# A change to a kernel

A Trainium2 kernel in raw Bass. Each change is traced through the code before it is run; then its result is given, and at the end why.

## The inputs

From the reference program:

~~~python
D_MODEL = 1024
BATCH = 1
SEQ = 512
DEPTH = 1
N_Q_HEADS = 8
N_KV_HEADS = 2
HEAD_DIM = 64
ATTN_WIDTH = N_Q_HEADS * HEAD_DIM
WINDOW = 128
BLOCK = 128
CONV_WIDTH = D_MODEL - ATTN_WIDTH
CONV_K = 3
QKV_COLS = (N_Q_HEADS + 2 * N_KV_HEADS) * HEAD_DIM
IN_COLS = QKV_COLS + 3 * CONV_WIDTH
N_EXPERTS = 32
TOP_K = 4
D_FF = D_MODEL
SWIGLU_ALPHA = 1.702
SWIGLU_LIMIT = 7.0
MOE_BLOCK = 128
EPS = 1e-5
kernel_name = "hymba_conv_swa_sink_alibi_moe"
_drawn_inputs = setup_inputs
def setup_inputs(seed: int = 0) -> dict:
    key = jax.random.key(seed)
    ks = jax.random.split(key, 16)
    f32 = jnp.float32
    nrm = lambda k, shape, scale: jax.random.normal(k, shape, f32) * scale
    return {
        'x': nrm(ks[0], (BATCH, SEQ, D_MODEL), 1.0),
        'g_mix': 1.0 + nrm(ks[1], (DEPTH, D_MODEL), 0.02),
        'w_in': nrm(ks[2], (DEPTH, D_MODEL, IN_COLS), D_MODEL ** -0.5),
        'conv_w': nrm(ks[3], (DEPTH, CONV_K, CONV_WIDTH), CONV_K ** -0.5),
        'sinks': nrm(ks[4], (DEPTH, N_Q_HEADS), 0.5),
        'g_attn_out': 1.0 + nrm(ks[5], (DEPTH, ATTN_WIDTH), 0.02),
        'g_conv_out': 1.0 + nrm(ks[6], (DEPTH, CONV_WIDTH), 0.02),
        'w_out': nrm(ks[7], (DEPTH, D_MODEL, D_MODEL), D_MODEL ** -0.5),
        'g_ffn': 1.0 + nrm(ks[8], (DEPTH, D_MODEL), 0.02),
        'w_router': nrm(ks[9], (DEPTH, D_MODEL, N_EXPERTS), D_MODEL ** -0.5),
        'b_router': nrm(ks[10], (DEPTH, N_EXPERTS), 0.01),
        'w1': nrm(ks[11], (DEPTH, N_EXPERTS, D_MODEL, 2 * D_FF), D_MODEL ** -0.5),
        'b1': nrm(ks[12], (DEPTH, N_EXPERTS, 2 * D_FF), 0.02),
        'w2': nrm(ks[13], (DEPTH, N_EXPERTS, D_FF, D_MODEL), D_FF ** -0.5),
        'b2': nrm(ks[14], (DEPTH, N_EXPERTS, D_MODEL), 0.02),
        'g_final': 1.0 + nrm(ks[15], (D_MODEL,), 0.02),
    }
def setup_inputs(seed=0):
    import zlib
    import numpy as np
    out = dict(_drawn_inputs(seed))
    spreads = {}
    factors = {'b1': 6.77, 'b2': 7.859, 'g_final': 2.865}
    for name, (base, spread) in spreads.items():
        noise = np.random.default_rng([zlib.crc32(name.encode()), seed]).standard_normal(out[name].shape)
        drawn = base * np.exp(spread * noise) if base else spread * noise
        out[name] = __import__('jax').numpy.asarray(drawn.astype(out[name].dtype))
    for name, factor in factors.items():
        out[name] = (out[name] * factor).astype(out[name].dtype)
    return out
~~~

## The kernel

This version passes the check below. Parts that the changes do not touch are left out, as marked.

~~~python
from contextlib import ExitStack
import concourse.bass as bass
from concourse import mybir
F32 = mybir.dt.float32
BF16 = mybir.dt.bfloat16
I32 = mybir.dt.int32
U32 = mybir.dt.uint32
ALU = mybir.AluOpType
ACT = mybir.ActivationFunctionType
AX_X = mybir.AxisListType.X
P = 128
D = 1024
SEQ = 512
TB = SEQ // P
KT = D // P
HEADS, KV_HEADS, HD = 8, 2, 64
GRP = HEADS // KV_HEADS
AW = HEADS * HD
CW = D - AW
CT = CW // P
CONV_K = 3
QKV = (HEADS + 2 * KV_HEADS) * HD
CONV_COLS = 3 * CW
E = 32
TOPK = 4
FF = 1024
STEPS = 4
FC = FF // STEPS
FK = FC // P
ALPHA = 1.702
LIMIT = 7.0
EPS = 1e-5
NEG = -1e30
UNUSED = 1 << 20
ROWS = SEQ * TOPK
LIST_BLOCKS = SEQ // P
MAX_OVERFLOW = ROWS // (P + 1)
OVF_ROWS = 16
def head_place(h):
    return (h % 2) * (HEADS // 2) + h // 2
def place_head(at):
    return (at % (HEADS // 2)) * 2 + at // (HEADS // 2)
def layer_kernel(nc, x, g_mix, w_in, conv_w, sinks, g_attn_out, g_conv_out, w_out,
                 g_ffn, w_router, b_router, w1, b1, w2, b2, g_final, out):
    ctx = ExitStack()
    with ctx:
        def sb(name, shape, dt=F32):
            return ctx.enter_context(nc.sbuf_tensor(name, shape, dt))
        def sem(name):
            return ctx.enter_context(nc.semaphore(name))
        h2_dram = nc.dram_tensor("h2_rows", (SEQ, D), F32).ap()
        list_dram = nc.dram_tensor("slot_list", (SEQ * E, 2), I32).ap()
        y_dram = nc.dram_tensor("expert_rows", (ROWS, D), F32).ap()
        ovf_dram = nc.dram_tensor("overflow_table", (OVF_ROWS, 4), I32).ap()
        X = sb("X", [P, TB, D])
        gain_a = sb("gain_a", [P, D])
        gain_ffn = sb("gain_ffn", [P, D])
        gain_attn = sb("gain_attn", [P, AW])
        ring1 = sb("ring1", [P, STEPS * KT * 2 * FC])
        ring2 = sb("ring2", [P, STEPS * FK * D])
        xnT = sb("xnT", [P, KT, SEQ])
        normed = sb("normed", [P, 2, D])
        scores = sb("scores", [P, HEADS, 2 * P])
        probsT = sb("probsT", [P, HEADS, 2, P])
        qT = sb("qT", [P, HEADS // 2, SEQ])
        kT = sb("kT", [P, KV_HEADS, SEQ])
        v_sb = sb("v_sb", [P, TB, P])
        c_gate = sb("c_gate", [P, SEQ])
        u_pad = sb("u_pad", [P, SEQ + CONV_K - 1])
        conv_y = sb("conv_y", [P, SEQ])
        convT = sb("convT", [P, CT, SEQ])
        attn_o = sb("attn_o", [P, AW])
        conv_junk = c_gate
        bias_split = sb("bias_split", [3 * E, 2 * FF + D], BF16)
        expert_sel = sb("expert_sel", [3 * E, E], BF16)
        bias_sel = sb("bias_sel", [3 * E, 2, P], BF16)
# ... lines 77 to 110 left out
        cur_slot = sb("cur_slot", [P, 2, 2], I32)
# ... lines 112 to 118 left out
        ps = ctx.enter_context(nc.psum_tensor("ps", [P, 8, 512], F32))
# ... lines 120 to 125 left out
        ring1_v = ring1[:, :].rearrange("p (s k h c) -> p s k h c", s=STEPS, k=KT, h=2)
        ring2_v = ring2[:, :].rearrange("p (s k n) -> p s k n", s=STEPS, k=FK)
        list_fill = slots[:, :, :, :].rearrange("p b e w -> p (b e w)")
        conv_sq = normed[:, :, :].rearrange("p a (c t) -> p (a c) t", c=2)
        attnT = qT
        picked = attn_o[:, 0:TOPK * E].rearrange("p (k e) -> p k e", k=TOPK)
        gathered = scores[:, :, :].rearrange("p (b c) s -> p b (c s)", b=2)
        blockT = probsT[:, :, :, :].rearrange("p (b c) k s -> p b (c k) s", b=2)
        gated_y = normed
        step_v = xnT[:, :, :].rearrange("p k t -> p (k t)")
        glu_c = step_v[:, 0:2 * FC].rearrange("p (b c) -> p b c", b=2)
# ... lines 137 to 142 left out
        X_SUM, X_STD, X_R, O_SUM, O_STD, O_R, C_STD, H_SUM, H_STD, H_R, F_SUM, F_STD, F_R = range(0, 13 * TB, TB)
        B_H, B_Y, B_T, B_X = 0, 2, 4, 5
# ... lines 145 to 149 left out
        w1_in = [sem(f"w1_in{j}") for j in range(STEPS)]
# ... lines 151 to 159 left out
        convproj_done, c_ready, conv_read = sem("convproj_done"), sem("c_ready"), sem("conv_read")
        convy_ready, sq_ready, convT_ready = sem("convy_ready"), sem("sq_ready"), sem("convT_ready")
        probs_turned, pT_act, pT_dve = sem("probs_turned"), sem("pT_act"), sem("pT_dve")
        pv_done, o_ready, ostd_ready, on_ready = sem("pv_done"), sem("o_ready"), sem("ostd_ready"), sem("on_ready")
# ... lines 164 to 172 left out
        list_filled, list_written, slots_in, tok_ready = sem("list_filled"), sem("list_written"), sem("slots_in"), sem("tok_ready")
        cur_copied, cur_ready = sem("cur_copied"), sem("cur_ready")
        rows_in = [sem(f"rows_in{b}") for b in range(2)]
        rows_cleared = sem("rows_cleared")
        rows_turned, blockT_a, blockT_b = sem("rows_turned"), sem("blockT_a"), sem("blockT_b")
        w1_done, h_read, glu_ready, lin_ready, sig_ready = sem("w1_done"), sem("h_read"), sem("glu_ready"), sem("lin_ready"), sem("sig_ready")
        prod_ready, actv_ready, act_turned, actT_ready = sem("prod_ready"), sem("actv_ready"), sem("act_turned"), sem("actT_ready")
        w2_done, y_ready = sem("w2_done"), sem("y_ready")
        y_out = [sem(f"y_out{b}") for b in range(2)]
        rows_ovf, y_ovf = sem("rows_ovf"), sem("y_ovf")
        all_scattered = sem("all_scattered")
        yrow_in = [sem(f"yrow_in{t}") for t in range(TB)]
        sum_ready, fstd_ready, fin_ready, out_written = sem("sum_ready"), sem("fstd_ready"), sem("fin_ready"), sem("out_written")
        dve_final, act_final = sem("dve_final"), sem("act_final")
        block = ctx.enter_context(nc.Block())
        def expert_blocks(eng, run):
            run(0, 0)
            run(1, 1)
            with eng.Fori(2, E - 2, 2) as i:
                run(i, 0)
                run(i + 1, 1)
            run(E - 2, 0)
            run(E - 1, 1)
        def overflow_blocks(eng, run):
            eng.wait_ge(ovf_in, 16)
            n_ovf = eng.value_load(ovf_row[0:1, 2:3], min_val=0, max_val=MAX_OVERFLOW)
            with eng.Fori(0, MAX_OVERFLOW) as o:
                with eng.If(n_ovf > o):
                    run(o, o + E)
        @block.sync
        def _(sp):
# ... lines 204 to 236 left out
            def load_w1(j, e):
                src = w1[0, e].rearrange("(k p) (h c) -> p k h c", p=P, h=2)
                for h in range(2):
                    sp.dma_start(ring1_v[:, j, :, h, :], src[:, :, h, j * FC:(j + 1) * FC]).then_inc(w1_in[j], 16)
            def load_w2(j, e):
                src = w2[0, e].rearrange("(s k p) n -> p s k n", p=P, k=FK)
                sp.dma_start(ring2_v[:, j, :, :], src[:, j, :, :]).then_inc(w2_in[j], 16)
            def load(i, _parity):
                for j in range(STEPS):
                    if isinstance(i, int) and i == 0:
                        if j == 0:
                            sp.wait_ge(convproj_done, CT)
                        if j == STEPS - 1:
                            sp.wait_ge(scores_read, TB)
                            sp.wait_ge(biases_ready, 2)
                        load_w1(j, i)
                        continue
                    sp.wait_ge(w1_done, (i - 1) * STEPS + j + 1)
                    load_w1(j, i)
                    sp.wait_ge(w2_done, (i - 1) * STEPS + j + 1)
                    load_w2(j, i)
                if isinstance(i, int) and i == 0:
# ... lines 259 to 262 left out
            def load_overflow(o, i):
                e = sp.value_load(ovf_row[0:1, bass.ds(o * 4, 1)], min_val=0, max_val=E - 1)
                for j in range(STEPS):
                    sp.wait_ge(w1_done, (i - 1) * STEPS + j + 1)
                    load_w1(j, e)
                    sp.wait_ge(w2_done, (i - 1) * STEPS + j + 1)
                    load_w2(j, e)
            overflow_blocks(sp, load_overflow)
# ... lines 271 to 279 left out
        def _(pe):
            mm = pe.matmul
            def turn_rows(src, bank):
                for k in range(KT):
                    ins = pe.transpose(ps[:, bank + k // 4, (k % 4) * P:(k % 4 + 1) * P],
                                       src[:, k * P:(k + 1) * P], ident[:, :])
                return ins
# ... lines 287 to 310 left out
            def turn_o(n):
                pe.wait_ge(on_ready, n + 1)
                if n >= 1:
                    pe.wait_ge(attnT_ready, n)
                for c in range(AW // P):
                    ins = pe.transpose(ps[:, 7, c * P:(c + 1) * P], attn_o[:, c * P:(c + 1) * P], ident[:, :])
                ins.then_inc(o_turned, 1)
# ... lines 318 to 408 left out
            def rank(t):
                g = 4 * (t % 2)
                pe.wait_ge(chosen_ready, t + 1)
                if t == 0:
                    pe.wait_ge(consts_ready, 2)
                ins = mm(ps[:, g + 3, 0:E], earlier[:, :], chosen[:, t, :], start=True, stop=(t == 0))
                if t:
                    ins = mm(ps[:, g + 3, 0:E], ones_bf[:, :], chosen_cum[:, t, :], start=False, stop=True)
                ins.then_inc(rank_done, 1)
# ... lines 418 to 424 left out
            pe.wait_ge(entries_ready, TB - 1)
            mm(ps[0:E, 0, 0:1], chosen_cum[:, TB, :], ones_bf[:, 0:1], start=True, stop=True).then_inc(counts_done, 1)
            pe.wait_ge(nb_ready, 1)
            mm(ps[0:OVF_ROWS, 1, 0:E], ovf_nb16[:, :], upto[:, :], start=True, stop=True)
            mm(ps[0:OVF_ROWS, 1, E:2 * E], ovf_nb16[:, :], ident_bf[:, :], start=True, stop=True).then_inc(prefix_done, 1)
            def turn_block(i, parity):
                pe.wait_ge(rows_in[parity], 16 * (i // 2 + 1) if isinstance(i, int) else half_up(i, parity) * 16)
                if not (isinstance(i, int) and i == 0):
                    pe.wait_ge(blockT_a, i)
                    pe.wait_ge(blockT_b, i)
                turn_rows(gathered[:, parity, :], B_X).then_inc(rows_turned, 1)
            def half_up(i, parity):
                return (i + 2 - parity) // 2
            def w1_step(i, j, parity):
                s = i * STEPS + j
                if j == 0:
                    pe.wait_ge(blockT_a, i + 1)
                    pe.wait_ge(blockT_b, i + 1)
                    pe.wait_ge(cur_ready, i + 1)
                if not isinstance(s, int) or s >= 2:
                    pe.wait_ge(h_read, s - 1)
                pe.wait_ge(w1_in[j], (i + 1) * 32)
                h = ps[:, B_H + j % 2, :]
                mm(h, bias_sel[:, parity, :], bias_split[:, 0:2 * FF].rearrange("p (h c) -> p h c", h=2)[:, :, j * FC:(j + 1) * FC],
                   start=True, stop=False)
                for k in range(KT):
                    ins = mm(h, blockT[:, parity, k, :], ring1_v[:, j, k, :, :].rearrange("p h c -> p (h c)"),
                             start=False, stop=(k == KT - 1))
                ins.then_inc(w1_done, 1)
            def turn_act(i, j):
                s = i * STEPS + j
                pe.wait_ge(actv_ready, s + 1)
                if not isinstance(s, int) or s >= 1:
                    pe.wait_ge(actT_ready, s)
                for k in range(FK):
                    ins = pe.transpose(ps[:, B_T, k * P:(k + 1) * P], act_v[:, j % 2, k * P:(k + 1) * P], ident[:, :])
                ins.then_inc(act_turned, 1)
# ... lines 462 to 495 left out
            def drain(i, parity):
                turn_act(i, 3)
                w2_step(i, 2, parity)
                w2_step(i, 3, parity)
# ... lines 500 to 503 left out
            drain(E - 1, 1)
            def overflow(o, i):
                pe.wait_ge(rows_ovf, (o + 1) * 16)
                pe.wait_ge(blockT_a, i)
                pe.wait_ge(blockT_b, i)
                turn_rows(gathered[:, 0, :], B_X).then_inc(rows_turned, 1)
                for j in range(STEPS):
                    w1_step(i, j, 0)
                    if j >= 1:
                        turn_act(i, j - 1)
                    if j >= 2:
                        w2_step(i, j - 2, 0)
                drain(i, 0)
            overflow_blocks(pe, overflow)
        @block.vector
        def _(dve):
            v = nc.vector
            chain = [0]
            def then(ins):
                chain[0] += 1
                ins.then_inc(dve_step, 1)
                dve.wait_ge(dve_step, chain[0])
            def norm(src, dst, gain, std_col, r_col, done):
                then(v.reciprocal(stat[:, r_col:r_col + 1], stat[:, std_col:std_col + 1]))
                return v.scalar_tensor_tensor(out=dst, in0=src, scalar=stat[:, r_col:r_col + 1], in1=gain,
                                              op0=ALU.mult, op1=ALU.mult).then_inc(done, 1)
            def xnT_half(t, bank, done):
                return v.tensor_copy(xnT[:, 4:8, t * P:(t + 1) * P],
                                     ps[:, bank, :].rearrange("p (k t) -> p k t", k=4)).then_inc(done, 1)
# ... lines 533 to 556 left out
            for n in range(TB):
# ... lines 558 to 570 left out
                then(v.tensor_tensor(smax[:, 5, :], smax[:, 4, :], esink[:, :], ALU.add))
                then(v.reciprocal(smax[:, 5, :], smax[:, 5, :]))
                dve.wait_ge(c_ready, n + 1)
                then(v.tensor_tensor(u_pad[:, CONV_K - 1:], c_gate[:, :], ps[:, 2, :], ALU.mult))
                if n >= 1:
                    dve.wait_ge(sq_ready, n)
                then(v.tensor_scalar(conv_y[:, :], u_pad[:, 0:SEQ], conv_wc[:, 0, n:n + 1], None, ALU.mult))
# ... lines 578 to 582 left out
                dve.sem_inc(convy_ready, 1)
                v.tensor_scalar(convT[:, n, :], conv_y[:, :], g_conv[:, n:n + 1], None, ALU.mult).then_inc(convT_ready, 1)
                for c in (1, 3):
                    dve.wait_ge(probs_turned, GRP * n + c + 1)
# ... lines 587 to 627 left out
            def place(t):
                b = t % 2
                dve.wait_ge(rank_done, t + 1)
                then(v.scalar_tensor_tensor(out=rankrow[:, b, :], in0=ps[:, 4 * b + 3, 0:E], scalar=float(E), in1=iota_e[:, 0, :],
                                            op0=ALU.mult, op1=ALU.add))
                then(v.tensor_tensor(picked[:, :, :], onehot[:, b, :, :], rankrow[:, b, :].unsqueeze(1).to_broadcast([P, TOPK, E]), ALU.mult))
                then(v.tensor_reduce(row_f[:, b, :], picked[:, :, :], AX_X, ALU.add))
                v.tensor_copy(row_i[:, t, :], row_f[:, b, :]).then_inc(entries_ready, 1)
# ... lines 636 to 666 left out
            v.tensor_copy(ovf_tab[:, :], ovf_f[:, 0:4]).then_inc(ovf_ready, 1)
            dve.wait_ge(slots_in, 16)
            v.tensor_scalar(slot_tok[:, :].unsqueeze(2), slots[:, :, :, :].rearrange("p b e w -> p (b e) w")[:, :, 0:1],
                            2, None, ALU.logical_shift_right).then_inc(tok_ready, 1)
            def block_rows(i):
                dve.wait_ge(rows_turned, i + 1)
                yield_parity = parity_of[0]
                v.tensor_copy(blockT[:, yield_parity, 4:8, :],
                              ps[:, B_X + 1, :].rearrange("p (k t) -> p k t", k=4)).then_inc(blockT_b, 1)
            parity_of = [0]
            def swiglu(i, j):
                s = i * STEPS + j
                b = j % 2
                h = ps[:, B_H + b, :]
                dve.wait_ge(w1_done, s + 1)
                v.tensor_scalar(glu_c[:, b, :], h[:, 0:FC], LIMIT, None, ALU.min).then_inc(glu_ready, 1)
                v.tensor_scalar(lin_c[:, b, :], h[:, FC:2 * FC], LIMIT, -LIMIT, ALU.min, ALU.max).then_inc(h_read, 1)
                dve.wait_ge(glu_ready, s + 1)
                dve.wait_ge(h_read, s + 1)
                v.scalar_tensor_tensor(out=prod[:, b, :], in0=lin_c[:, b, :], scalar=1.0, in1=glu_c[:, b, :],
                                       op0=ALU.add, op1=ALU.mult).then_inc(prod_ready, 1)
                dve.wait_ge(prod_ready, s + 1)
                dve.wait_ge(sig_ready, s + 1)
                if not isinstance(s, int) or s >= 2:
                    dve.wait_ge(act_turned, s - 1)
                v.tensor_tensor(act_v[:, b, :], prod[:, b, :], sig[:, b, :], ALU.mult).then_inc(actv_ready, 1)
            def elementwise(i, parity):
                swiglu(i, 0)
                swiglu(i, 1)
                swiglu(i, 2)
                if not (isinstance(i, int) and i == E - 1):
                    parity_of[0] = 1 - parity
                    if not (isinstance(i, int) and i == 0):
                        dve.wait_ge(w1_done, i * STEPS)
                    block_rows(i + 1)
                swiglu(i, 3)
            dve.wait_ge(ovf_in, 16)
            parity_of[0] = 0
            block_rows(0)
            expert_blocks(dve, elementwise)
            def overflow(o, i):
                parity_of[0] = 0
                block_rows(i)
                for j in range(STEPS):
                    swiglu(i, j)
            overflow_blocks(dve, overflow)
            dve.wait_ge(gfinal_in, 16)
            for t in range(TB):
# ... lines 715 to 725 left out
                v.scalar_tensor_tensor(out=y[:, 0, :], in0=X[:, t, :], scalar=stat[:, F_R + t:F_R + t + 1], in1=gain_a[:, :],
                                       op0=ALU.mult, op1=ALU.mult).then_inc(fin_ready, 1)
        @block.scalar
        def _(act):
            a = nc.scalar
            chain = [0]
            def then(ins):
                chain[0] += 1
                ins.then_inc(act_step, 1)
                act.wait_ge(act_step, chain[0])
            def row_std(src, junk, n, total, col, done):
                then(a.activation(junk, src, ACT.Square, accum_out=stat[:, total:total + 1]))
                a.activation(stat[:, col:col + 1], stat[:, total:total + 1], ACT.Sqrt, scale=1.0 / n, bias=eps_col[:, :]).then_inc(done, 1)
            def xnT_half(t, bank, done):
                a.activation(xnT[:, 0:4, t * P:(t + 1) * P], ps[:, bank, :].rearrange("p (k t) -> p k t", k=4),
                             ACT.Copy).then_inc(done, 1)
# ... lines 742 to 751 left out
            act.wait_ge(proj_done, 2)
            a.activation(qT[:, 0, :], ps[:, 5, :], ACT.Copy).then_inc(proj_act, 1)
            act.wait_ge(proj_done, 4)
            a.activation(qT[:, 2, :], ps[:, 7, :], ACT.Copy).then_inc(proj_act, 1)
            act.wait_ge(proj_done, 6)
            a.activation(v_sb[:, :, :], ps[:, 5, :].rearrange("p (t d) -> p t d", t=TB), ACT.Copy).then_inc(proj_act, 1)
            for n in range(TB):
                k0 = 0 if n else 1
# ... lines 760 to 764 left out
                act.wait_ge(convproj_done, n + 1)
                if n >= 1:
                    act.wait_ge(conv_read, n)
                a.activation(c_gate[:, :], ps[:, 1, :], ACT.Copy).then_inc(c_ready, 1)
                for c in (0, 2):
                    act.wait_ge(probs_turned, GRP * n + c + 1)
                    if c == 0 and n >= 1:
                        act.wait_ge(pv_done, n)
                    a.activation(probsT[:, 2 * c:2 * c + 2, k0:2, :],
                                 ps[:, 4, :].rearrange("p (h k t) -> p h k t", h=2, k=2)[:, :, k0:2, :], ACT.Copy).then_inc(pT_act, 1)
                act.wait_ge(convy_ready, n + 1)
                a.activation(conv_sq[:, n, :], conv_y[:, :], ACT.Square).then_inc(sq_ready, 1)
                act.wait_ge(o_ready, n + 1)
                row_std(attn_o[:, :], conv_junk[:, :], AW, O_SUM + n, O_STD + n, ostd_ready)
                act.wait_ge(o_turned, n + 1)
                a.activation(attnT[:, :, n * P:(n + 1) * P], ps[:, 7, :].rearrange("p (c t) -> p c t", c=AW // P),
                             ACT.Copy).then_inc(attnT_ready, 1)
            act.wait_ge(csum_done, 1)
            a.activation(stat[:, C_STD:C_STD + TB], ps[:, 6, 0:TB], ACT.Sqrt, scale=1.0 / CW, bias=eps_col[:, :]).then_inc(cstd_ready, 1)
# ... lines 784 to 794 left out
                    b = u % 2
                    a.activation(top_x[:, b, :], top8[:, b, 0:TOPK], ACT.Exp, bias=rt_small[:, b, 0:1],
                                 accum_out=rt_small[:, b, 1:2]).then_inc(gexp_ready, 1)
            def first_half_rows(i, parity):
                act.wait_ge(rows_turned, i + 1)
                a.activation(blockT[:, parity, 0:4, :], ps[:, B_X, :].rearrange("p (k t) -> p k t", k=4),
                             ACT.Copy).then_inc(blockT_a, 1)
            def turned_act(i, j):
                s = i * STEPS + j
                act.wait_ge(act_turned, s + 1)
                if not isinstance(s, int) or s >= 2:
                    act.wait_ge(w2_done, s - 1)
                a.activation(actT[:, j % 2, :, :], ps[:, B_T, 0:FC].rearrange("p (k t) -> p k t", k=FK),
                             ACT.Copy).then_inc(actT_ready, 1)
            def sigmoid(i, j):
                s = i * STEPS + j
                act.wait_ge(glu_ready, s + 1)
                if not isinstance(s, int) or s >= 2:
                    act.wait_ge(actv_ready, s - 1)
                a.activation(sig[:, j % 2, :], glu_c[:, j % 2, :], ACT.Sigmoid, scale=ALPHA).then_inc(sig_ready, 1)
            def result(i, parity):
                act.wait_ge(w2_done, (i + 1) * STEPS)
                act.wait_ge(cur_ready, i + 1)
                if isinstance(i, int):
                    if i >= 2:
                        act.wait_ge(y_out[parity], 16 * (i // 2))
                else:
                    act.wait_ge(y_out[parity], (i - parity) // 2 * 16)
                a.activation(gated_y[:, parity, :], ps_y, ACT.Copy,
                             scale=cur_slot[:, parity, 1:2].bitcast(F32)).then_inc(y_ready, 1)
            def evacuate(i, parity):
                first = isinstance(i, int) and i == 0
                if not first:
                    turned_act(i - 1, 3)
                sigmoid(i, 0)
                turned_act(i, 0)
                sigmoid(i, 1)
                if not first:
                    result(i - 1, 1 - parity)
                turned_act(i, 1)
                sigmoid(i, 2)
                if not (isinstance(i, int) and i == E - 1):
                    if not first:
                        act.wait_ge(w1_done, i * STEPS)
                    first_half_rows(i + 1, 1 - parity)
                turned_act(i, 2)
                sigmoid(i, 3)
            act.wait_ge(h2_stored, 16 * TB)
            first_half_rows(0, 0)
            expert_blocks(act, evacuate)
            turned_act(E - 1, 3)
            result(E - 1, 1)
            def overflow(o, i):
                first_half_rows(i, 0)
                for j in range(STEPS):
                    if j:
                        turned_act(i, j - 1)
                    sigmoid(i, j)
                turned_act(i, STEPS - 1)
                act.wait_ge(w2_done, (i + 1) * STEPS)
                act.wait_ge(cur_ready, i + 1)
                act.wait_ge(y_out[0], 16 * E // 2)
                a.activation(gated_y[:, 0, :], ps_y, ACT.Copy, scale=cur_slot[:, 0, 1:2].bitcast(F32)).then_inc(y_ready, 1)
            overflow_blocks(act, overflow)
            for t in range(TB):
# ... lines 860 to 864 left out
        def _(pool):
            g = nc.gpsimd
            chain = [0]
            def then(ins):
                chain[0] += 1
                ins.then_inc(pool_step, 1)
                pool.wait_ge(pool_step, chain[0])
            def keep_unless_zero(view, base, pattern, mult, fill):
                return g.affine_select(out=view, in_=view, compare_op=ALU.not_equal, fill=fill, base=base,
                                       pattern=pattern, channel_multiplier=mult)
# ... lines 875 to 906 left out
            def split(cols, n):
                raw = bias_raw[:, 0:n]
                for s in range(3):
                    for q in range(s, 3):
                        then(g.tensor_copy(bias_split[q * E:(q + 1) * E, cols:cols + n], raw[q * E:(q + 1) * E, :]))
                    if s < 2:
                        for q in range(s + 1, 3):
                            then(g.tensor_tensor(raw[q * E:(q + 1) * E, :], raw[q * E:(q + 1) * E, :],
                                                 bias_split[q * E:(q + 1) * E, cols:cols + n], ALU.subtract))
# ... lines 916 to 928 left out
            g.dma_start(slots[:, :, :, :].rearrange("p b e w -> p b (e w)"),
                        list_dram.rearrange("(b p e) w -> p b (e w)", p=P, e=E)).then_inc(slots_in, 16)
            pool.wait_ge(ovf_ready, 2)
            g.dma_start(ovf_dram, ovf_tab[:, :]).then_inc(ovf_stored, 16)
# ... lines 933 to 936 left out
            g.memset(gathered[:, :, :], 0.0).then_inc(rows_cleared, 1)
            pool.wait_ge(slots_in, 16)
            pool.wait_ge(tok_ready, 1)
            pool.wait_ge(rows_cleared, 1)
            last_token, last_row = pool.to_reg(SEQ - 1), pool.to_reg(ROWS - 1)
            slots_flat = slots[:, :, :, :].rearrange("p b e w -> p (b e) w")
            def fetch(i, parity, expert, column, done):
                g.tensor_copy(cur_tok[:, parity, :], slot_tok[:, bass.ds(column, 1)])
                g.tensor_copy(cur_slot[:, parity, :].unsqueeze(1), slots_flat[:, bass.ds(column, 1), :])
                g.tensor_copy(bias_sel[:, parity, :], expert_sel[:, bass.ds(expert, 1)].to_broadcast([3 * E, P])).then_inc(cur_copied, 1)
                pool.wait_ge(cur_copied, i + 1)
                pool.sem_inc(cur_ready, 1)
                g.indirect_dma_start(gathered[:, parity, :], None, h2_dram, bass.IndirectOffsetOnAxis(cur_tok[:, parity, :], 0),
                                     bounds_check=last_token, oob_is_err=False).then_inc(done, 16)
            def prepare(i, parity):
                if not isinstance(i, int) or i >= 2:
                    pool.wait_ge(rows_turned, i - 1)
                    pool.wait_ge(w2_done, (i - 2) * STEPS + 1)
                    pool.wait_ge(y_out[parity], 16 * (i // 2) if isinstance(i, int) else (i - parity) // 2 * 16)
                fetch(i, parity, i, i, rows_in[parity])
            def scatter(i, parity, done):
                pool.wait_ge(slots_in, 16)
                pool.wait_ge(y_ready, i + 1)
                g.indirect_dma_start(y_dram, bass.IndirectOffsetOnAxis(cur_slot[:, parity, 0:1], 0), gated_y[:, parity, :], None,
                                     bounds_check=last_row, oob_is_err=False).then_inc(done, 16)
            def move(i, parity):
                if isinstance(i, int) and i == 0:
                    prepare(0, 0)
                else:
                    scatter(i - 1, 1 - parity, y_out[1 - parity])
                if not (isinstance(i, int) and i == E - 1):
                    prepare(i + 1, 1 - parity)
            pool.wait_ge(h2_stored, 16 * TB)
            expert_blocks(pool, move)
            scatter(E - 1, 1, y_out[1])
            for b in range(2):
                pool.wait_ge(y_out[b], 16 * E // 2)
            def overflow(o, i):
                e = pool.value_load(ovf_row[0:1, bass.ds(o * 4, 1)], min_val=0, max_val=E - 1)
                column = pool.value_load(ovf_row[0:1, bass.ds(o * 4 + 1, 1)], min_val=0, max_val=LIST_BLOCKS * E - 1)
                fetch(i, 0, e, column, rows_ovf)
                scatter(i, 0, y_ovf)
                pool.wait_ge(y_ovf, (o + 1) * 16)
            overflow_blocks(pool, overflow)
            pool.sem_inc(all_scattered, 1)
_INS = ["x", "g_mix", "w_in", "conv_w", "sinks", "g_attn_out", "g_conv_out", "w_out",
        "g_ffn", "w_router", "b_router", "w1", "b1", "w2", "b2", "g_final"]
def kernel(**inputs):
# ... lines 985 to 990 left out
    for name in _INS:
        a = _np.ascontiguousarray(inputs[name])
        arrays[f"in_{name}"] = a
        args.append(nc.dram_tensor(f"in_{name}", a.shape, _mybir.dt.from_np(a.dtype), kind="ExternalInput").ap())
    args.append(nc.dram_tensor("out", (1, SEQ, D), F32, kind="ExternalOutput").ap())
# ... lines 996 to 999 left out
~~~

## The check

Each version is built for the chip and then run in the instruction-level simulator with its race detector on. The run must end, and the outputs must be finite and agree with the reference within bounds. A version can fail by a data race, a semaphore race, a deadlock, NaN or inf, wrong values, a read of memory that it has not written, or a refusal by the build. The simulator fills memory that was never written with NaN and refuses most reads of bytes that still belong to an earlier tile.

## Change 1, to the kernel above

~~~diff
--- before.py
+++ after.py
@@ -2,6 +2,7 @@
 import concourse.bass as bass
 from concourse import mybir
 F32 = mybir.dt.float32
+F32R = mybir.dt.float32r
 BF16 = mybir.dt.bfloat16
 I32 = mybir.dt.int32
 U32 = mybir.dt.uint32
@@ -27,6 +28,9 @@
 STEPS = 4
 FC = FF // STEPS
 FK = FC // P
+PIECES = 4
+PK = KT // PIECES
+PIECE = PK * 2 * FC
 ALPHA = 1.702
 LIMIT = 7.0
 EPS = 1e-5
@@ -46,6 +50,8 @@
     with ctx:
         def sb(name, shape, dt=F32):
             return ctx.enter_context(nc.sbuf_tensor(name, shape, dt))
+        def sb_r(name, shape, offset):
+            return nc.alloc_sbuf_tensor_at(name, shape, F32R, offset=offset)
         def sem(name):
             return ctx.enter_context(nc.semaphore(name))
         h2_dram = nc.dram_tensor("h2_rows", (SEQ, D), F32).ap()
@@ -57,20 +63,19 @@
         gain_ffn = sb("gain_ffn", [P, D])
         gain_attn = sb("gain_attn", [P, AW])
         ring1 = sb("ring1", [P, STEPS * KT * 2 * FC])
+        w1_lo = sb_r("w1_lo", [P, STEPS, PIECES, PIECE], nc.sbuf_base - STEPS * KT * 2 * FC * 4)
         ring2 = sb("ring2", [P, STEPS * FK * D])
         xnT = sb("xnT", [P, KT, SEQ])
         normed = sb("normed", [P, 2, D])
         scores = sb("scores", [P, HEADS, 2 * P])
         probsT = sb("probsT", [P, HEADS, 2, P])
-        qT = sb("qT", [P, HEADS // 2, SEQ])
-        kT = sb("kT", [P, KV_HEADS, SEQ])
-        v_sb = sb("v_sb", [P, TB, P])
-        c_gate = sb("c_gate", [P, SEQ])
+        blockT_hi = sb_r("blockT_hi", [P, 2, KT, P], nc.sbuf_base - HEADS * 2 * P * 4)
+        mixer = sb("mixer", [P, PIECES * PIECE + 2 * KT * P])
+        w1_hi = sb_r("w1_hi", [P, PIECES, PIECE], nc.sbuf_base - (PIECES * PIECE + 2 * KT * P) * 4)
+        blockT_lo = sb_r("blockT_lo", [P, 2, KT, P], nc.sbuf_base - 2 * KT * P * 4)
         u_pad = sb("u_pad", [P, SEQ + CONV_K - 1])
         conv_y = sb("conv_y", [P, SEQ])
-        convT = sb("convT", [P, CT, SEQ])
         attn_o = sb("attn_o", [P, AW])
-        conv_junk = c_gate
         bias_split = sb("bias_split", [3 * E, 2 * FF + D], BF16)
         expert_sel = sb("expert_sel", [3 * E, E], BF16)
         bias_sel = sb("bias_sel", [3 * E, 2, P], BF16)
@@ -127,10 +132,14 @@
         ring2_v = ring2[:, :].rearrange("p (s k n) -> p s k n", s=STEPS, k=FK)
         list_fill = slots[:, :, :, :].rearrange("p b e w -> p (b e w)")
         conv_sq = normed[:, :, :].rearrange("p a (c t) -> p (a c) t", c=2)
+        qT = mixer[:, 0:4 * SEQ].rearrange("p (a t) -> p a t", a=HEADS // 2)
+        kT = mixer[:, 4 * SEQ:6 * SEQ].rearrange("p (g t) -> p g t", g=KV_HEADS)
+        v_sb = mixer[:, 6 * SEQ:7 * SEQ].rearrange("p (t d) -> p t d", t=TB)
+        c_gate = mixer[:, 7 * SEQ:8 * SEQ]
+        convT = mixer[:, 8 * SEQ:12 * SEQ].rearrange("p (c t) -> p c t", c=CT)
         attnT = qT
         picked = attn_o[:, 0:TOPK * E].rearrange("p (k e) -> p k e", k=TOPK)
         gathered = scores[:, :, :].rearrange("p (b c) s -> p b (c s)", b=2)
-        blockT = probsT[:, :, :, :].rearrange("p (b c) k s -> p b (c k) s", b=2)
         gated_y = normed
         step_v = xnT[:, :, :].rearrange("p k t -> p (k t)")
         glu_c = step_v[:, 0:2 * FC].rearrange("p (b c) -> p b c", b=2)
@@ -174,16 +183,20 @@
         cur_copied, cur_ready = sem("cur_copied"), sem("cur_ready")
         rows_in = [sem(f"rows_in{b}") for b in range(2)]
         rows_cleared = sem("rows_cleared")
-        rows_turned, blockT_a, blockT_b = sem("rows_turned"), sem("blockT_a"), sem("blockT_b")
-        w1_done, h_read, glu_ready, lin_ready, sig_ready = sem("w1_done"), sem("h_read"), sem("glu_ready"), sem("lin_ready"), sem("sig_ready")
+        rows_turned, rows_hi, rows_lo = sem("rows_turned"), sem("rows_hi"), sem("rows_lo")
+        hi_ready, lo_ready, w1_used, slot_ready = sem("hi_ready"), sem("lo_ready"), sem("w1_used"), sem("slot_ready")
+        h_read, glu_ready, sig_ready = sem("h_read"), sem("glu_ready"), sem("sig_ready")
         prod_ready, actv_ready, act_turned, actT_ready = sem("prod_ready"), sem("actv_ready"), sem("act_turned"), sem("actT_ready")
         w2_done, y_ready = sem("w2_done"), sem("y_ready")
+        scatter_begun = sem("scatter_begun")
         y_out = [sem(f"y_out{b}") for b in range(2)]
         rows_ovf, y_ovf = sem("rows_ovf"), sem("y_ovf")
         all_scattered = sem("all_scattered")
         yrow_in = [sem(f"yrow_in{t}") for t in range(TB)]
         sum_ready, fstd_ready, fin_ready, out_written = sem("sum_ready"), sem("fstd_ready"), sem("fin_ready"), sem("out_written")
         dve_final, act_final = sem("dve_final"), sem("act_final")
+        def raw_piece(j, q):
+            return ring1_v[:, j, q * PK:(q + 1) * PK, :, :].rearrange("p k h c -> p (k h c)")
         block = ctx.enter_context(nc.Block())
         def expert_blocks(eng, run):
             run(0, 0)
@@ -251,7 +264,7 @@
                             sp.wait_ge(biases_ready, 2)
                         load_w1(j, i)
                         continue
-                    sp.wait_ge(w1_done, (i - 1) * STEPS + j + 1)
+                    sp.wait_ge(w1_used, ((i - 1) * STEPS + j + 1) * PIECES)
                     load_w1(j, i)
                     sp.wait_ge(w2_done, (i - 1) * STEPS + j + 1)
                     load_w2(j, i)
@@ -263,7 +276,7 @@
             def load_overflow(o, i):
                 e = sp.value_load(ovf_row[0:1, bass.ds(o * 4, 1)], min_val=0, max_val=E - 1)
                 for j in range(STEPS):
-                    sp.wait_ge(w1_done, (i - 1) * STEPS + j + 1)
+                    sp.wait_ge(w1_used, ((i - 1) * STEPS + j + 1) * PIECES)
                     load_w1(j, e)
                     sp.wait_ge(w2_done, (i - 1) * STEPS + j + 1)
                     load_w2(j, e)
@@ -430,27 +443,29 @@
             def turn_block(i, parity):
                 pe.wait_ge(rows_in[parity], 16 * (i // 2 + 1) if isinstance(i, int) else half_up(i, parity) * 16)
                 if not (isinstance(i, int) and i == 0):
-                    pe.wait_ge(blockT_a, i)
-                    pe.wait_ge(blockT_b, i)
+                    pe.wait_ge(rows_lo, i * 2)
                 turn_rows(gathered[:, parity, :], B_X).then_inc(rows_turned, 1)
             def half_up(i, parity):
                 return (i + 2 - parity) // 2
             def w1_step(i, j, parity):
                 s = i * STEPS + j
                 if j == 0:
-                    pe.wait_ge(blockT_a, i + 1)
-                    pe.wait_ge(blockT_b, i + 1)
+                    pe.wait_ge(rows_lo, (i + 1) * 2)
                     pe.wait_ge(cur_ready, i + 1)
                 if not isinstance(s, int) or s >= 2:
                     pe.wait_ge(h_read, s - 1)
-                pe.wait_ge(w1_in[j], (i + 1) * 32)
                 h = ps[:, B_H + j % 2, :]
                 mm(h, bias_sel[:, parity, :], bias_split[:, 0:2 * FF].rearrange("p (h c) -> p h c", h=2)[:, :, j * FC:(j + 1) * FC],
                    start=True, stop=False)
-                for k in range(KT):
-                    ins = mm(h, blockT[:, parity, k, :], ring1_v[:, j, k, :, :].rearrange("p h c -> p (h c)"),
-                             start=False, stop=(k == KT - 1))
-                ins.then_inc(w1_done, 1)
+                for q in range(PIECES):
+                    pe.wait_ge(lo_ready, s * PIECES + q + 1)
+                    for k in range(q * PK, (q + 1) * PK):
+                        cols = slice((k % PK) * 2 * FC, (k % PK + 1) * 2 * FC)
+                        x_hi, x_lo = blockT_hi[:, parity, k, :], blockT_lo[:, parity, k, :]
+                        mm(h, x_hi, w1_hi[:, q, cols], start=False, stop=False)
+                        mm(h, x_hi, w1_lo[:, j, q, cols], start=False, stop=False)
+                        ins = mm(h, x_lo, w1_hi[:, q, cols], start=False, stop=(k == KT - 1))
+                    ins.then_inc(w1_used, 1)
             def turn_act(i, j):
                 s = i * STEPS + j
                 pe.wait_ge(actv_ready, s + 1)
@@ -504,8 +519,7 @@
             drain(E - 1, 1)
             def overflow(o, i):
                 pe.wait_ge(rows_ovf, (o + 1) * 16)
-                pe.wait_ge(blockT_a, i)
-                pe.wait_ge(blockT_b, i)
+                pe.wait_ge(rows_lo, i * 2)
                 turn_rows(gathered[:, 0, :], B_X).then_inc(rows_turned, 1)
                 for j in range(STEPS):
                     w1_step(i, j, 0)
@@ -571,7 +585,7 @@
                 then(v.tensor_tensor(smax[:, 5, :], smax[:, 4, :], esink[:, :], ALU.add))
                 then(v.reciprocal(smax[:, 5, :], smax[:, 5, :]))
                 dve.wait_ge(c_ready, n + 1)
-                then(v.tensor_tensor(u_pad[:, CONV_K - 1:], c_gate[:, :], ps[:, 2, :], ALU.mult))
+                then(v.tensor_tensor(u_pad[:, CONV_K - 1:], c_gate, ps[:, 2, :], ALU.mult))
                 if n >= 1:
                     dve.wait_ge(sq_ready, n)
                 then(v.tensor_scalar(conv_y[:, :], u_pad[:, 0:SEQ], conv_wc[:, 0, n:n + 1], None, ALU.mult))
@@ -668,19 +682,27 @@
             dve.wait_ge(slots_in, 16)
             v.tensor_scalar(slot_tok[:, :].unsqueeze(2), slots[:, :, :, :].rearrange("p b e w -> p (b e) w")[:, :, 0:1],
                             2, None, ALU.logical_shift_right).then_inc(tok_ready, 1)
-            def block_rows(i):
-                dve.wait_ge(rows_turned, i + 1)
-                yield_parity = parity_of[0]
-                v.tensor_copy(blockT[:, yield_parity, 4:8, :],
-                              ps[:, B_X + 1, :].rearrange("p (k t) -> p k t", k=4)).then_inc(blockT_b, 1)
-            parity_of = [0]
-            def swiglu(i, j):
+            def low_rows(i, parity):
+                for b in range(2):
+                    dve.wait_ge(rows_hi, i * 2 + b + 1)
+                    half = slice(4 * b, 4 * b + 4)
+                    v.tensor_tensor(blockT_lo[:, parity, half, :], ps[:, B_X + b, :].rearrange("p (k t) -> p k t", k=4),
+                                    blockT_hi[:, parity, half, :].bitcast(F32), ALU.subtract).then_inc(rows_lo, 1)
+            def low_piece(i, j, q):
+                dve.wait_ge(hi_ready, (i * STEPS + j) * PIECES + q + 1)
+                v.tensor_tensor(w1_lo[:, j, q, :], raw_piece(j, q), w1_hi[:, q, :].bitcast(F32), ALU.subtract).then_inc(lo_ready, 1)
+            def swiglu(i, j, after):
+                if after:
+                    for q in range(PIECES - 1):
+                        low_piece(*after, q)
                 s = i * STEPS + j
                 b = j % 2
                 h = ps[:, B_H + b, :]
-                dve.wait_ge(w1_done, s + 1)
+                dve.wait_ge(w1_used, (s + 1) * PIECES)
                 v.tensor_scalar(glu_c[:, b, :], h[:, 0:FC], LIMIT, None, ALU.min).then_inc(glu_ready, 1)
                 v.tensor_scalar(lin_c[:, b, :], h[:, FC:2 * FC], LIMIT, -LIMIT, ALU.min, ALU.max).then_inc(h_read, 1)
+                if after:
+                    low_piece(*after, PIECES - 1)
                 dve.wait_ge(glu_ready, s + 1)
                 dve.wait_ge(h_read, s + 1)
                 v.scalar_tensor_tensor(out=prod[:, b, :], in0=lin_c[:, b, :], scalar=1.0, in1=glu_c[:, b, :],
@@ -691,24 +713,24 @@
                     dve.wait_ge(act_turned, s - 1)
                 v.tensor_tensor(act_v[:, b, :], prod[:, b, :], sig[:, b, :], ALU.mult).then_inc(actv_ready, 1)
             def elementwise(i, parity):
-                swiglu(i, 0)
-                swiglu(i, 1)
-                swiglu(i, 2)
-                if not (isinstance(i, int) and i == E - 1):
-                    parity_of[0] = 1 - parity
-                    if not (isinstance(i, int) and i == 0):
-                        dve.wait_ge(w1_done, i * STEPS)
-                    block_rows(i + 1)
-                swiglu(i, 3)
+                last = isinstance(i, int) and i == E - 1
+                for j in range(STEPS):
+                    swiglu(i, j, (i, j + 1) if j < STEPS - 1 else None if last else (i + 1, 0))
+                    if j == 2 and not last:
+                        if not (isinstance(i, int) and i == 0):
+                            dve.wait_ge(w1_used, i * STEPS * PIECES)
+                        low_rows(i + 1, 1 - parity)
             dve.wait_ge(ovf_in, 16)
-            parity_of[0] = 0
-            block_rows(0)
+            for q in range(PIECES):
+                low_piece(0, 0, q)
+            low_rows(0, 0)
             expert_blocks(dve, elementwise)
             def overflow(o, i):
-                parity_of[0] = 0
-                block_rows(i)
+                low_rows(i, 0)
+                for q in range(PIECES):
+                    low_piece(i, 0, q)
                 for j in range(STEPS):
-                    swiglu(i, j)
+                    swiglu(i, j, (i, j + 1) if j < STEPS - 1 else None)
             overflow_blocks(dve, overflow)
             dve.wait_ge(gfinal_in, 16)
             for t in range(TB):
@@ -765,7 +787,7 @@
                 act.wait_ge(convproj_done, n + 1)
                 if n >= 1:
                     act.wait_ge(conv_read, n)
-                a.activation(c_gate[:, :], ps[:, 1, :], ACT.Copy).then_inc(c_ready, 1)
+                a.activation(c_gate, ps[:, 1, :], ACT.Copy).then_inc(c_ready, 1)
                 for c in (0, 2):
                     act.wait_ge(probs_turned, GRP * n + c + 1)
                     if c == 0 and n >= 1:
@@ -775,7 +797,7 @@
                 act.wait_ge(convy_ready, n + 1)
                 a.activation(conv_sq[:, n, :], conv_y[:, :], ACT.Square).then_inc(sq_ready, 1)
                 act.wait_ge(o_ready, n + 1)
-                row_std(attn_o[:, :], conv_junk[:, :], AW, O_SUM + n, O_STD + n, ostd_ready)
+                row_std(attn_o[:, :], c_gate, AW, O_SUM + n, O_STD + n, ostd_ready)
                 act.wait_ge(o_turned, n + 1)
                 a.activation(attnT[:, :, n * P:(n + 1) * P], ps[:, 7, :].rearrange("p (c t) -> p c t", c=AW // P),
                              ACT.Copy).then_inc(attnT_ready, 1)
@@ -795,10 +817,17 @@
                     b = u % 2
                     a.activation(top_x[:, b, :], top8[:, b, 0:TOPK], ACT.Exp, bias=rt_small[:, b, 0:1],
                                  accum_out=rt_small[:, b, 1:2]).then_inc(gexp_ready, 1)
-            def first_half_rows(i, parity):
+            def high_rows(i, parity):
                 act.wait_ge(rows_turned, i + 1)
-                a.activation(blockT[:, parity, 0:4, :], ps[:, B_X, :].rearrange("p (k t) -> p k t", k=4),
-                             ACT.Copy).then_inc(blockT_a, 1)
+                for b in range(2):
+                    a.activation(blockT_hi[:, parity, 4 * b:4 * b + 4, :], ps[:, B_X + b, :].rearrange("p (k t) -> p k t", k=4),
+                                 ACT.Copy).then_inc(rows_hi, 1)
+            def high_piece(i, j, q):
+                n = (i * STEPS + j) * PIECES + q
+                act.wait_ge(w1_in[j], (i + 1) * 32)
+                if not isinstance(n, int) or n >= PIECES:
+                    act.wait_ge(w1_used, n - PIECES + 1)
+                a.activation(w1_hi[:, q, :], raw_piece(j, q), ACT.Copy).then_inc(hi_ready, 1)
             def turned_act(i, j):
                 s = i * STEPS + j
                 act.wait_ge(act_turned, s + 1)
@@ -814,7 +843,7 @@
                 a.activation(sig[:, j % 2, :], glu_c[:, j % 2, :], ACT.Sigmoid, scale=ALPHA).then_inc(sig_ready, 1)
             def result(i, parity):
                 act.wait_ge(w2_done, (i + 1) * STEPS)
-                act.wait_ge(cur_ready, i + 1)
+                act.wait_ge(slot_ready, i + 1)
                 if isinstance(i, int):
                     if i >= 2:
                         act.wait_ge(y_out[parity], 16 * (i // 2))
@@ -822,37 +851,43 @@
                     act.wait_ge(y_out[parity], (i - parity) // 2 * 16)
                 a.activation(gated_y[:, parity, :], ps_y, ACT.Copy,
                              scale=cur_slot[:, parity, 1:2].bitcast(F32)).then_inc(y_ready, 1)
+            def step(i, j, before, after):
+                if after:
+                    for q in range(PIECES - 1):
+                        high_piece(*after, q)
+                if before:
+                    turned_act(*before)
+                sigmoid(i, j)
+                if after:
+                    high_piece(*after, PIECES - 1)
             def evacuate(i, parity):
                 first = isinstance(i, int) and i == 0
-                if not first:
-                    turned_act(i - 1, 3)
-                sigmoid(i, 0)
-                turned_act(i, 0)
-                sigmoid(i, 1)
-                if not first:
-                    result(i - 1, 1 - parity)
-                turned_act(i, 1)
-                sigmoid(i, 2)
-                if not (isinstance(i, int) and i == E - 1):
-                    if not first:
-                        act.wait_ge(w1_done, i * STEPS)
-                    first_half_rows(i + 1, 1 - parity)
-                turned_act(i, 2)
-                sigmoid(i, 3)
+                last = isinstance(i, int) and i == E - 1
+                for j in range(STEPS):
+                    step(i, j, (i, j - 1) if j else None if first else (i - 1, STEPS - 1),
+                         (i, j + 1) if j < STEPS - 1 else None if last else (i + 1, 0))
+                    if j == 1 and not first:
+                        result(i - 1, 1 - parity)
+                    if j == 2 and not last:
+                        if not first:
+                            act.wait_ge(w1_used, i * STEPS * PIECES)
+                        high_rows(i + 1, 1 - parity)
+            for q in range(PIECES):
+                high_piece(0, 0, q)
             act.wait_ge(h2_stored, 16 * TB)
-            first_half_rows(0, 0)
+            high_rows(0, 0)
             expert_blocks(act, evacuate)
             turned_act(E - 1, 3)
             result(E - 1, 1)
             def overflow(o, i):
-                first_half_rows(i, 0)
+                high_rows(i, 0)
+                for q in range(PIECES):
+                    high_piece(i, 0, q)
                 for j in range(STEPS):
-                    if j:
-                        turned_act(i, j - 1)
-                    sigmoid(i, j)
+                    step(i, j, (i, j - 1) if j else None, (i, j + 1) if j < STEPS - 1 else None)
                 turned_act(i, STEPS - 1)
                 act.wait_ge(w2_done, (i + 1) * STEPS)
-                act.wait_ge(cur_ready, i + 1)
+                act.wait_ge(slot_ready, i + 1)
                 act.wait_ge(y_out[0], 16 * E // 2)
                 a.activation(gated_y[:, 0, :], ps_y, ACT.Copy, scale=cur_slot[:, 0, 1:2].bitcast(F32)).then_inc(y_ready, 1)
             overflow_blocks(act, overflow)
@@ -942,7 +977,6 @@
             slots_flat = slots[:, :, :, :].rearrange("p b e w -> p (b e) w")
             def fetch(i, parity, expert, column, done):
                 g.tensor_copy(cur_tok[:, parity, :], slot_tok[:, bass.ds(column, 1)])
-                g.tensor_copy(cur_slot[:, parity, :].unsqueeze(1), slots_flat[:, bass.ds(column, 1), :])
                 g.tensor_copy(bias_sel[:, parity, :], expert_sel[:, bass.ds(expert, 1)].to_broadcast([3 * E, P])).then_inc(cur_copied, 1)
                 pool.wait_ge(cur_copied, i + 1)
                 pool.sem_inc(cur_ready, 1)
@@ -952,20 +986,27 @@
                 if not isinstance(i, int) or i >= 2:
                     pool.wait_ge(rows_turned, i - 1)
                     pool.wait_ge(w2_done, (i - 2) * STEPS + 1)
-                    pool.wait_ge(y_out[parity], 16 * (i // 2) if isinstance(i, int) else (i - parity) // 2 * 16)
                 fetch(i, parity, i, i, rows_in[parity])
+            def take_slots(parity, column):
+                g.tensor_copy(cur_slot[:, parity, :].unsqueeze(1), slots_flat[:, bass.ds(column, 1), :]).then_inc(slot_ready, 1)
             def scatter(i, parity, done):
-                pool.wait_ge(slots_in, 16)
+                pool.wait_ge(slot_ready, i + 1)
                 pool.wait_ge(y_ready, i + 1)
+                pool.sem_inc(scatter_begun, 1)
                 g.indirect_dma_start(y_dram, bass.IndirectOffsetOnAxis(cur_slot[:, parity, 0:1], 0), gated_y[:, parity, :], None,
                                      bounds_check=last_row, oob_is_err=False).then_inc(done, 16)
             def move(i, parity):
                 if isinstance(i, int) and i == 0:
                     prepare(0, 0)
-                else:
-                    scatter(i - 1, 1 - parity, y_out[1 - parity])
                 if not (isinstance(i, int) and i == E - 1):
                     prepare(i + 1, 1 - parity)
+                if not isinstance(i, int):
+                    pool.wait_ge(y_out[parity], (i - parity) // 2 * 16)
+                elif i >= 2:
+                    pool.wait_ge(y_out[parity], 16 * (i // 2))
+                take_slots(parity, i)
+                if not (isinstance(i, int) and i == 0):
+                    scatter(i - 1, 1 - parity, y_out[1 - parity])
             pool.wait_ge(h2_stored, 16 * TB)
             expert_blocks(pool, move)
             scatter(E - 1, 1, y_out[1])
@@ -975,6 +1016,7 @@
                 e = pool.value_load(ovf_row[0:1, bass.ds(o * 4, 1)], min_val=0, max_val=E - 1)
                 column = pool.value_load(ovf_row[0:1, bass.ds(o * 4 + 1, 1)], min_val=0, max_val=LIST_BLOCKS * E - 1)
                 fetch(i, 0, e, column, rows_ovf)
+                take_slots(0, column)
                 scatter(i, 0, y_ovf)
                 pool.wait_ge(y_ovf, (o + 1) * 16)
             overflow_blocks(pool, overflow)
~~~

### Trace

1. The diff, in order.
 - Constants: F32R; PIECES=4, PK=2, PIECE=1024.
 - `sb_r`: F32R tensors at fixed offsets. `w1_lo` lies over `ring1`, `blockT_hi` over `probsT`, `w1_hi` and `blockT_lo` over the new `mixer`.
 - `qT`, `kT`, `v_sb`, `c_gate`, `convT` become views of `mixer`; `blockT` and `conv_junk` go.
 - Semaphores: `rows_hi`, `rows_lo`, `hi_ready`, `lo_ready`, `w1_used`, `slot_ready`, `scatter_begun` come; `blockT_a`, `blockT_b`, `w1_done`, `lin_ready` go.
 - SP: reload of a `ring1` slot waits on `w1_used`.
 - PE: `turn_block`, `w1_step`, `overflow` use `rows_lo`, `lo_ready`; three matmuls per k into bank 0 or 1.
 - DVE: `low_rows`, `low_piece`, `swiglu` with `after`.
 - ACT: `high_rows`, `high_piece`, `step`, `evacuate`, `slot_ready` in `result`.
 - Pool: the `cur_slot` copy moves from `fetch` to `take_slots`; `prepare` loses its `y_out` wait; in `move`, `scatter` goes after `prepare`.

2. Overlays. `mixer` is 4*1024 + 2*8*128 = 6144 floats. The old five were 2048+1024+512+512+2048 = 6144, so no growth. `w1_hi` covers 0..4095: qT 0..2047, kT to 3071, v_sb to 3583, c_gate to 4095. `blockT_lo` covers 4096..6143, which is `convT`. `w1_lo` has 4*4*1024 = 16384 floats, as `ring1` has 4*8*2*256. Each offset is `nc.sbuf_base` minus the size just allocated, or for `blockT_lo` minus the last 2048 floats of `mixer`, so sizes and places agree. Piece q of `w1_lo[j]` sits on the bytes of `raw_piece(j, q)`, since k, h, c are contiguous there.

3. First writes over old data. `high_piece(0, 0, q)` overwrites attnT ahead of `act.wait_ge(h2_stored, 16 * TB)`. Is the output projection finished by then? On ACT's queue it follows the router Exp of the last tile, whose inputs come from the projected rows. The exact waits sit in left-out lines (out_proj, route); the printed dependence supports the order. `blockT_lo` is written by DVE after the routing tables, later still.

4. Weight pieces. ACT waits `w1_in[j]` at (i+1)*32, both DMAs in full, and writes `w1_hi[:, q]` only once `w1_used` reaches n-3. For n=4 (step 1, q=0) that is 1: PE has used piece 0 of step 0. DVE waits `hi_ready` n+1, subtracts element on element in place, increments `lo_ready`; PE waits that. SP's reload of slot j for expert 1 waits (j+1)*4. PE's use follows DVE's write and ACT's read, so DMA overwrites nothing live.

5. Row pieces and PSUM. ACT reads bank 5, increments `rows_hi`, reads bank 6; DVE reads bank 5 after count 2i+1 and bank 6 after 2i+2. The two engines never share a bank unordered. PE's next `turn_rows` waits `rows_lo` at 2i, closing banks 5 and 6. The other-parity `blockT_hi`/`blockT_lo` is rewritten after `w1_used` i*16, every w1 step of i-1 complete.

6. Deadlock? At step s, ACT needs `w1_used` 4s+1..4s+3, then `act_turned` s, then `glu_ready` s+1, then the fourth piece. DVE posts `glu_ready` and `h_read` before waiting for the fourth `hi_ready`; `actv_ready` s came from the previous swiglu. At s=0 the prologue supplies all four pieces; at s=127 `after` is None. In overflow, pieces of (i, 0) are made after the rows. No cycle appears in the printed lines.

7. `cur_slot`. `take_slots(parity, i)` waits for the scatter of i-2 through `y_out[parity]`: at i=2 that is 16, at i=31 it is 240. ACT and the scatter wait `slot_ready` i+1. Writers and readers are ordered. `scatter_begun` is only incremented.

8. Pool reordering. The old `move(1)` began with `scatter(0, 0, y_out[0])`, then `prepare(2, 0)` waited `y_out[0]` at 16. The scatter needed `y_ready` 1, so all of expert 0's w2 steps had completed on PE. The new `move(1)` begins with `prepare(2, 0)`, whose only waits are `rows_turned` 1 and `w2_done` 1. `fetch` then writes `cur_tok[:, 0]` and `bias_sel[:, 0, :]`. Are the readers of both finished?

9. `cur_tok[:, 0]` and `gathered[:, 0]`: `rows_turned` 1 follows PE's wait on `rows_in[0]`, so the gather landed and was turned. These are covered.

10. `bias_sel[:, 0, :]` is read in every `w1_step(0, j, 0)` by `mm(h, bias_sel[:, parity, :], ...)`, j=3 included. `w2_done` 1 announces the first w2 step of expert 0. Does that step follow `w1_step(0, 3)`? `compute` and `w2_step` are left out. `drain` runs `turn_act(i, 3)`, `w2_step(i, 2)`, `w2_step(i, 3)`, so steps 0 and 1 belong to the earlier loop, and the printed `overflow` loop has `if j >= 2: w2_step(i, j - 2, 0)`. In that pattern w2 step 0 falls after `w1_step(.., 2)` and before `w1_step(.., 3)`. ACT's waits suit the same lag: `turned_act(i, 2)` needs `w2_done` 4i+1.

11. With that order, after `w2_done` 1 the Pool may copy expert 2's selector column into `bias_sel[:, 0, :]` while PE's `w1_step(0, 3)` still has its bias matmul to do. That matmul waits only `h_read` 2, not on Pool. The other Pool waits do not help: `move(0)` contains no scatter, and `rows_turned` 1 dates from the first turn. The engines run unsynchronised apart from semaphores, as the Trainium skill's architecture overview states. Nothing orders the read against the write.

12. A middle trip, i=10: `prepare(11)` in `move(10)` waits `rows_turned` 10 and `w2_done` 9*4+1 = 37, and Pool has also waited `y_ready` 9 in `move(9)` (experts 0..8). `w1_step(9, 3)` reads parity 1, just what is overwritten; only `w2_done` 37 touches expert 9, its step 0. The hole repeats. The last such trip, `prepare(31)` in `move(30)`, is alike against `w1_step(29, 3)`. Overflow fetches are safe: both `y_out` stand at 256 before the first, and each later one follows the `y_ovf` wait of the block before.

13. Weighing. Overlays, piece hand-offs, PSUM banks and slot copies close. Builder treatment of the F32R operands is unseen; nothing printed shows a refusal. The removal of the scatter and `y_out` from ahead of `prepare` leaves `bias_sel` guarded by a `w2_done` count that is reached before the fourth w1 step's read, given the lag shown in `overflow` and `drain`. The forecast is a data race on `bias_sel[:, 0, :]` between Pool's fetch for expert 2 and PE's `w1_step(0, 3)`; if not detected, a wrong bias would follow. The doubt is the hidden order in `compute`.

Verdict before the run: it fails with a data race (chance of passing: 24 in 100).

### Result

The version failed with a data race.

~~~text
RaceCondition: Single-core race (core 0)
WRITE(bias_sel) without proper synchronization with prior op READ(bias_sel) which is PE instruction #620, but this WRITE is only synchronized with PE instructions through #611.
Prior Instruction I-1243 :  PE Matmult wait:S[h_read]>=2 out=[dt.float32@ps_set+512:[[4096, 128], [1, 512]]] in=[dt.bfloat16@bias_split_set+768:[[3072, 96], [1024, 2], [1, 256]], dt.bfloat16@bias_sel_set:[[256, 96], [1, 128]]] start_tensor_calc=True stop_tensor_calc=False tile_size=(128, 128) tile_position=(0, 0) 
Current Instruction I-4920 :  PL TensorCopy out=[dt.bfloat16@bias_sel_set:[[256, 96], [1, 128]]] in=[dt.bfloat16@expert_sel_set+2:[[32, 96], [0, 128]]]  update:S[cur_copied]++1
~~~

## Trying a fix

Step 11 found it. I-4920 is the copy of expert 2's selector column (`expert_sel_set+2`) in `fetch`; I-1243, PE #620, is the bias matmul of `w1_step(0, 3)`: `h_read` 2, bank 1, columns from 768. Pool's waits reach only PE #611. The repair must order all four w1 steps first.

~~~diff
--- before.py
+++ after.py
@@ -987,4 +987,5 @@
                     pool.wait_ge(rows_turned, i - 1)
                     pool.wait_ge(w2_done, (i - 2) * STEPS + 1)
+                    pool.wait_ge(w1_used, (i - 1) * STEPS * PIECES)
                 fetch(i, parity, i, i, rows_in[parity])
             def take_slots(parity, column):
~~~

For expert 2 the count is 16, posted by the last matmul of `w1_step(0, 3)`, after its bias read; loop trips scale alike. Expert i-2 needs only fetches and slots that Pool issued earlier, so no cycle appears. The kept `w2_done` wait likely covers the second-layer bias read, whose place is left out. A later read there, or a fault after the first blocks, is the remaining risk. Chance of passing: 82 in 100.

The patched version passed the check.

The pass bears out the cause and the count of 16; the patched version was not run on a chip. It cures the fault. What it gives up is overlap: the whole fetch, gather included, waits for the fourth w1 step, though only the `bias_sel` copy needs it. A wait just before that copy would order the same read (not run), but the gather stands behind the copy on Pool and would still wait.

Two points of the forecast need care. "Expert i-2 needs only fetches and slots" is false: `result` also waits on `y_out`, from a scatter that Pool issued earlier too. The place of the second-layer bias read was a guess at left-out lines; with w2 step 0 ahead of the fourth w1 step, the kept `w2_done` wait adds no order.

## Why change 1 failed

The rule, from the message, is that a write must be synchronized with the earlier read. Before the change, `scatter(i - 1, ...)` stood ahead of `prepare(i + 1, ...)`. Its `y_ready` wait stood for a result that ACT writes only after all four w2 steps of that expert, so every w1 step was over and `bias_sel` was free.

A chip is exposed too (not run): the Trainium skill's architecture overview says engines synchronize only through semaphores, so the fourth step could take expert 2's bias.

The trace in hindsight. The forecast was right. Steps 8, 10 and 11 decided it. One side claim is false, in step 12: "only `w2_done` 37 touches expert 9". `rows_turned` 10 counts blocks 0 to 9, so it touches expert 9 as well, though that turn precedes its w1 steps and does not protect `bias_sel`. Step 10 rested on the left-out `compute` and `w2_step`, inferred from `overflow`; the message agrees with that inference. Step 3 rested on left-out lines of the output projection and the routing; the patched version raised nothing there. The F32R doubt of step 13 is settled for this check, as the patched version was built and passed.

To carry over. When a change moves a scatter behind a prefetch or drops its completion wait, list each buffer the prefetch rewrites and check that the remaining counts cover its last reader, here the bias matmul of the fourth w1 step and not the first w2 step.
